# A change to a kernel

A Trainium2 kernel in raw Bass. Each change is traced through the code before it is run; then its result is given, and at the end why.

## The inputs

From the reference program:

~~~python
D_MODEL = 1024
BATCH = 1
SEQ = 2048
DEPTH = 1
D_MIX = D_MODEL
HEAD_DIM = 64
W_A = D_MIX // 4
W_B = D_MIX // 4
W_C = D_MIX - W_A - W_B
N_HEADS_A = W_A // HEAD_DIM
N_Q_HEADS = W_C // HEAD_DIM
GQA_GROUP = 4
N_KV_HEADS = N_Q_HEADS // GQA_GROUP
KV_W = N_KV_HEADS * HEAD_DIM
CHUNK = 128
CONV_WIDTH = 31
CONV_PAD = CONV_WIDTH // 2
WINDOW = 128
BLOCK = 128
N_BUCKETS = 32
MAX_DISTANCE = 128
LN_EPS = 1e-5
NEG_INF = -1e30
DEEPNORM_ALPHA = (2 * DEPTH) ** 0.25
DEEPNORM_BETA = (8 * DEPTH) ** -0.25
SPLITS = (W_A, W_A, W_A,
          W_B, W_B, W_B,
          W_C, KV_W, KV_W, W_C)
D_IN = 3 * W_A + 3 * W_B + 2 * W_C + 2 * KV_W
ATTN_WIDTH = 3 * D_MODEL // 4
N_ATTN_HEADS = ATTN_WIDTH // HEAD_DIM
CONV_WIDTH_2 = D_MODEL - ATTN_WIDTH
MIX_WIDTH = ATTN_WIDTH + CONV_WIDTH_2
IN_WIDTH = 4 * ATTN_WIDTH + 4 * CONV_WIDTH_2
CONV_K = 3
DILATED_PATTERNS = ((128, 1), (512, 4), (2048, 16))
ROPE_THETA = 10000.0
NORM_EPS = 1e-6
_drawn_inputs = setup_inputs
def setup_inputs(seed=0):
    out = dict(first_inputs(seed))
    for name, value in second_inputs(seed + 1).items():
        if name != "x":
            out[name + "_2"] = value
    return out
def setup_inputs(seed=0):
    import zlib
    import numpy as np
    out = dict(_drawn_inputs(seed))
    spreads = {}
    factors = {'gmlp_ln_g': 7.308,
     'gmlp_ln_b': 8.0,
     'b_spatial': 3.601,
     'conv_b': 8.0,
     'conv_ln_g': 6.17,
     'conv_ln_b': 8.0,
     'attn_sink': 64.0,
     'rel_bias': 3.238,
     'norm_pre_g_2': 3.735,
     'norm_post_g_2': 46.444}
    for name, (base, spread) in spreads.items():
        noise = np.random.default_rng([zlib.crc32(name.encode()), seed]).standard_normal(out[name].shape)
        drawn = base * np.exp(spread * noise) if base else spread * noise
        out[name] = __import__('jax').numpy.asarray(drawn.astype(out[name].dtype))
    for name, factor in factors.items():
        out[name] = (out[name] * factor).astype(out[name].dtype)
    return out
~~~

## The kernel

This version passes the check below. Parts that the changes do not touch are left out, as marked.

~~~python
import concourse.bass as bass
from concourse import mybir
F32 = mybir.dt.float32
FR = mybir.dt.float32r
FH = mybir.dt.float16
BF = mybir.dt.bfloat16
ALU = mybir.AluOpType
ACT = mybir.ActivationFunctionType
S, D = 2048, 1024
NT = S // 128
NEG = -1e30
LN_EPS = 1e-5
RMS_EPS = 1e-6
DEEPNORM = 2 ** 0.25
PATTERNS = (1, 4, 16)
PSCALE = 1024.0
# ... lines 17 to 36 left out
        for sem, n in flat(after):
# ... lines 38 to 40 left out
    def do(self, fn, *after, sem=None, by=1):
        self.wait(*after)
        ins = fn(self.eng)
        if sem is None:
            return None
        ins.then_inc(sem.h, by)
        return sem.bump(by)
class Ring:
    def __init__(self, bufs, sems=None):
        self.bufs, self.sems = bufs, sems
        self.free = [[] for _ in bufs]
        self.i = -1
    def take(self):
        self.i = (self.i + 1) % len(self.bufs)
        free, self.free[self.i] = self.free[self.i], []
        return self.i, self.bufs[self.i], free
def two_block_program(nc, A, out, ctx, stack):
    pe, act, dve, pool, sp = (Queue(e) for e in (nc.tensor, nc.scalar, nc.vector, nc.gpsimd, nc.sync))
    queues = (pe, act, dve, pool, sp)
    sems = []
# ... lines 61 to 70 left out
    d_st, d_ev, d_lo, d_mx, d_nm, d_pt, d_cv = (sem("dve_" + n) for n in ("st", "ev", "lo", "mx", "nm", "pt", "cv"))
    g_pw, g_w, g_el = (sem("pool_" + n) for n in ("pw", "w", "el"))
    m_first, m_const = sem("dma_first"), sem("dma_const")
    slot_sems = {}
    def slots(name, n):
        if name not in slot_sems:
            slot_sems[name] = [sem(f"dma_{name}{i}") for i in range(n)]
        return slot_sems[name]
# ... lines 79 to 85 left out
    def sb(name, shape, dt=F32, scope=ctx):
        return scope.enter_context(nc.sbuf_tensor(name, shape, dt))
# ... lines 88 to 92 left out
        def take(self):
            self.i = (self.i + 1) % len(self.ids)
            b = self.ids[self.i]
            free, bank_free[b] = bank_free[b], []
            return b, banks[b], free
# ... lines 98 to 132 left out
    class Norm:
# ... lines 134 to 142 left out
        def fetch(self, g):
            tiles = []
            for t in range(4):
                i, x, free = self.xs.take()
                r = (4 * g + t) * 128
                tiles.append((i, x, sp.do(lambda e: e.dma_start(x[:], self.src[r:r + 128, :]), free, sem=self.xs.sems[i], by=16)))
            self.fetched = tiles
# ... lines 150 to 194 left out
    class Weights:
        def __init__(self, tag, scope, w, n=2, width=256):
# ... lines 197 to 200 left out
        def load(self, cols, fast=False):
            i, raw, free = self.raw.take()
            at = 0
            for c, n in cols:
                t = sp.do(lambda e, raw=raw, at=at, c=c, n=n: e.dma_start(raw[:, :, at:at + n], self.w[:, :, c:c + n]),
                          free, sem=self.raw.sems[i], by=16)
                at += n
            j, hb, hfree = self.hi.take()
            hi, lo = hb[:], self.lo[j][:]
            (q1_, s1_), (q2_, s2_) = ((act, a_hi), (dve, d_lo)) if fast else ((pool, g_w), (pool, g_w))
            t_h = q1_.do(lambda e: copy_hi(q1_)(e, hi, raw[:]), t, hfree, sem=s1_)
            t_l = q2_.do(lambda e: e.tensor_tensor(lo, raw[:], f(hi), ALU.subtract), t_h, hfree, sem=s2_)
            self.raw.free[i] = [t_l]
            return j, hi, lo, t_l
# ... lines 215 to 223 left out
    class Dense:
        def __init__(self, weights, xh, xl, bk):
            self.w, self.xh, self.xl, self.bk, self.loaded = weights, xh, xl, bk, []
        def load(self, chunk, fast=False):
            self.loaded.append((chunk, self.w.load(chunk[0], fast)))
# ... lines 229 to 255 left out
        def run(self, chunks, then=None):
            order = list(chunks) + ([then] if then else [])
            if not self.loaded:
                self.load(order[0])
            for n, c in enumerate(chunks):
                if n + 1 < len(order):
                    self.load(order[n + 1])
                chunk, w = self.loaded.pop(0)
                assert chunk is c
                for g in range(4):
                    self.group(chunk, w, g)
        def run_with_norm(self, norm, first, second, then):
            norm.scale(0)
            self.load(first, fast=True)
            for g in range(4):
                t = norm.turn(g, self.bk)
                if g == 0:
                    self.load(second, fast=True)
                if g < 3:
                    norm.fetch(g + 1)
                    norm.scale(g + 1)
# ... lines 277 to 283 stand in the diff
        return list(flat(x if isinstance(x, list) else [x]))
    class Stage:
        def __init__(self, tag, scope, n=3, t=2, halves=True):
            self.f = Ring([sb(f"{tag}s{i}", [128, 512], scope=scope) for i in range(n)], slots("sf", 4))
            halves = 2 if halves else 0
            self.h = Ring([sb(f"{tag}sh{i}", [128, 512], FR, scope=scope) for i in range(halves)], slots("sh", 2))
            self.l = Ring([sb(f"{tag}sl{i}", [128, 512], FR, scope=scope) for i in range(halves)], slots("sl", 2))
            self.t = Ring([sb(f"{tag}st{i}", [128, 512], scope=scope) for i in range(t)])
        def store(self, ring, i, buf, dst, src, after):
            t = sp.do(lambda e: e.dma_start(dst, src), after, sem=ring.sems[i], by=16)
# ... lines 294 to 304 left out
        def silu2(self, dst_of):
            def evacuate(bank, i, t):
                k, tb, tfree = self.t.take()
                t1 = act.do(lambda e: e.activation(tb[:], bank[:], ACT.Tanh, scale=0.5), t, tfree, sem=a_ev)
                j, buf, free = self.f.take()
                t2 = dve.do(lambda e: e.scalar_tensor_tensor(buf[:], tb[:], 1.0, bank[:], ALU.add, ALU.mult), t1, free, sem=d_ev)
                self.t.free[k] = [t2]
                dst, nat = dst_of(i)
                self.store(self.f, j, buf, dst, buf[:].rearrange("p (u c) -> p u c", u=2) if nat else buf[:], t2)
                return t2
            return evacuate
        def split(self, src, scale, t, hi_dst, lo_dst, shape=None):
# ... lines 317 to 319 left out
            t2 = dve.do(lambda e: e.scalar_tensor_tensor(lb[:], src, scale, f(hb[:]), ALU.mult, ALU.subtract), t1, lfree, sem=d_lo)
# ... lines 321 to 325 left out
    class Values:
        def __init__(self, tag, scope, tiles, heads, ones=False):
            self.nt, self.nh, self.ones = tiles, heads, ones
            self.o = Ring([sb(f"{tag}vo{i}", [128, tiles, heads, 194 if ones else 192], BF, scope=scope) for i in range(2)], slots("vo", 2))
            self.t_one = [pool.do(lambda e: e.memset(o[:, :, :, 64:66], 1.0), sem=g_el) for o in self.o.bufs] if ones else None
            self.r = Ring([sb(f"{tag}vr{i}", [128, 512], scope=scope) for i in range(2)])
        def split(self, bank, t, dst):
# ... lines 333 to 340 left out
            t2 = dve.do(lambda e: e.tensor_tensor(view(r[:]), view(bank[:]), part(0), ALU.subtract), t1, rfree, sem=d_lo)
            t3 = act.do(lambda e: e.activation(part(1), view(r[:]), ACT.Copy), t2, sem=a_hi)
            t4 = dve.do(lambda e: e.tensor_tensor(part(2), view(r[:]), part(1), ALU.subtract), t3, sem=d_lo)
# ... lines 344 to 347 left out
    ug = scratch("ug", [S, 256])
    yab = scratch("yab", [S, 512])
    sbg = scratch("sbg", [S, 256])
    scg = scratch("scg", [S, 512])
# ... lines 352 to 359 left out
    AU, AV, AG, BA, BB, BG, CQ, CK, CV, CG = 0, 256, 512, 768, 1024, 1280, 1536, 2048, 2176, 2304
    with stack() as sc:
# ... lines 362 to 365 left out
        mm = Dense(wts, xh, xl, bk)
# ... lines 367 to 371 left out
        with stack() as s2:
            stg = Stage("s0", s2, n=0, t=0)
# ... lines 374 to 380 left out
            def kv_evac(bank, i, t):
# ... lines 382 to 384 left out
                rows = slice(512 * (i - 4), 512 * (i - 4) + 512)
# ... lines 386 to 397 left out
        with stack() as s2:
            stg = Stage("s1", s2, halves=False)
# ... lines 400 to 403 left out
            def conv_chunk(c):
                state = {}
                def evacuate(bank, i, t):
# ... lines 407 to 411 left out
                        t1 = act.do(lambda e: e.activation(ain[:, cols], bank[:], ACT.Copy, scale=0.5), t, conv_state["free"], sem=a_ev)
# ... lines 413 to 416 left out
                    t2 = dve.do(lambda e: e.scalar_tensor_tensor(ain[:, cols], tb[:], 1.0, ain[:, cols], ALU.add, ALU.mult),
# ... lines 418 to 441 left out
            def bias_steps():
                ld = slots("ld", 8)
                t1 = sp.do(lambda e: e.dma_start(oneh[:], A["c_onehot"]), sem=ld[0], by=16)
                t2 = sp.do(lambda e: e.dma_start(relb[:], A["rel_bias"]), sem=ld[1], by=16)
                t3 = sp.do(lambda e: e.dma_start(mrow[:], A["c_window"]), sem=ld[2], by=16)
                t_fl = sp.do(lambda e: e.dma_start(flip[:], A["c_flip"]), sem=ld[3], by=16)
                yield
                b, bank, bfree = mm.bk.take()
                t4 = pe.do(lambda e: e.matmul(bank[0:8, :], relb[:], oneh[:], start=True, stop=True), bfree, t1, t2, sem=p_mm)
                t5 = dve.do(lambda e: e.tensor_tensor(mrow[:], bank[0:8, :], mrow[:], ALU.add), t4, t3, sem=d_ev)
                bank_free[b] = [t5]
                t6 = sp.do(lambda e: e.dma_start(toep, mrow[:]), t5, sem=ld[4], by=16)
                for h in range(8):
                    i, rev, free = brev.take()
                    src = bass.AP(toep.tensor, h * 512, [[1, 128], [1, 384]])
                    t7 = sp.do(lambda e: e.dma_start(rev[:], src), t6, free, sem=brev.sems[i], by=16)
# ... lines 458 to 464 left out
                    bout.free[j] = [sp.do(lambda e: e.dma_start(biasd[:, h, :], o[:]), t9, sem=bout.sems[j], by=16)]
# ... lines 466 to 473 left out
            def ug_chunk(c):
                def evacuate(bank, i, t):
# ... lines 476 to 483 left out
                    t2 = dve.do(lambda e: e.scalar_tensor_tensor(th, th, 1.0, view[:, :, 128:256], ALU.add, ALU.mult), t1, sem=d_ev)
                    t3 = dve.do(lambda e: e.scalar_tensor_tensor(o, th, 0.5, uu, ALU.mult, ALU.mult), t2, free, sem=d_ev)
                    stg.t.free[k] = [t3]
                    stg.store(stg.f, j, buf, ug[256 * i:256 * i + 256, 128 * c:128 * c + 128].rearrange("(u p) c -> p u c", p=128), o, t3)
# ... lines 488 to 490 left out
            av = [[(AV, 256)], "n", None]
            chunks = [conv0,
                      ([(CG, 256)], "n", with_late(stg.silu2(nat(scg, 0)))), ([(BG, 256)], "n", with_late(stg.silu2(nat(sbg, 0)))),
                      ([(BA + 128, 128), (BB + 128, 128)], "f", conv_chunk(1)),
                      ([(AU, 128), (AG, 128)], "n", with_late(ug_chunk(0))), ([(AU + 128, 128), (AG + 128, 128)], "n", with_late(ug_chunk(1)))]
            mm.run(chunks, av)
            some_late(99)
            phase_end()
        with stack() as s2:
# ... lines 500 to 508 stand in the diff
            rows_ = {n: sb("row" + n, [128, 256], scope=s2) for n in ("ag", "ab", "cg", "cb")}
            t_ws = sp.do(lambda e: e.dma_start(ws[:], A["w_spatial"][0].rearrange("h i j -> i h j")), sem=ld[0], by=16)
            for n, a in (("ag", "gmlp_ln_g"), ("ab", "gmlp_ln_b"), ("cg", "conv_ln_g"), ("cb", "conv_ln_b")):
                t_rows = sp.do(lambda e: e.dma_start(rows_[n][:], A[a][0].partition_broadcast(128)), sem=ld[1], by=16)
# ... lines 513 to 515 left out
                    try:
                        next(task)
                    except StopIteration:
                        tasks.remove(task)
            def with_tasks(evacuate, start=None):
# ... lines 521 to 527 stand in the diff
            def moments(src, after):
                k, (st, mv, rs), free = small.take()
                for u in range(2):
                    t = dve.do(lambda e: e.bn_stats(st[:, u, :], src[:, u, :]), after, free, sem=d_st)
                for u in range(2):
                    t = dve.do(lambda e: e.bn_aggr(mv[:, u, :], st[:, u, :]), t, sem=d_st)
                return k, mv, rs, rsqrt(rs[:, :, 0], mv[:, :, 1], LN_EPS, t)
            def normalise(dst, src, m, after):
                k, mv, rs, t_r = m
                for u in range(2):
                    t = dve.do(lambda e: e.tensor_scalar(dst[:, u, :], src[:, u, :], mv[:, u, 0:1], rs[:, u, :], ALU.subtract, ALU.mult),
                               t_r, after, sem=d_ev)
                small.free[k] = [t]
                return t
            def affine(v, gain, shift, after):
                wide = [128, 2, 256]
                t = pool.do(lambda e: e.tensor_tensor(v[:], v[:], rows_[gain][:].unsqueeze(1).to_broadcast(wide), ALU.mult), after, t_rows, sem=g_el)
                return pool.do(lambda e: e.tensor_tensor(v[:], v[:], rows_[shift][:].unsqueeze(1).to_broadcast(wide), ALU.add), t, sem=g_el)
            def spatial_weights():
                yield
                b, bank, bfree = mm.bk.take()
                pe.wait(bfree, t_ws)
                for h in range(4):
                    t = pe.do(lambda e: e.transpose(bank[:, 128 * h:128 * h + 128], ws[:, h, :], ident[:]), sem=p_tr if h == 3 else None)
                wflat = wsh[:].rearrange("p h i -> p (h i)")
                t1 = act.do(lambda e: e.activation(wflat, bank[:], ACT.Copy), t, sem=a_hi)
                t2 = dve.do(lambda e: e.tensor_tensor(wsl[:].rearrange("p h i -> p (h i)"), bank[:], f(wflat), ALU.subtract), t1, sem=d_lo)
# ... lines 555 to 568 stand in the diff
                yield
                b, bank, bfree = mm.bk.take()
                pe.wait(bfree, t_l, spatial_w)
                for h in range(4):
                    hs = slice(64 * h, 64 * h + 64)
                    t = products(bank[:, 128 * h:128 * h + 128], lambda _: (wsh[:, h, :], wsl[:, h, :]), lambda _: (vh[:, :, hs], vl[:, :, hs]), 1, p_mm)
                spatial_free[:] = [t]
                for h in range(4):
                    hs = slice(64 * h, 64 * h + 64)
                    t2 = dve.do(lambda e: e.scalar_tensor_tensor(
# ... lines 579 to 591 stand in the diff
                for q in range(4):
                    u, c = q // 2, q % 2
                    t = pe.do(lambda e: e.transpose(bank[:, 128 * q:128 * q + 128], y[:, c, 128 * u:128 * u + 128], ident[:]), sem=p_tr if q == 3 else None)
# ... lines 595 to 601 stand in the diff
                yield
                l, tb, tfree = stg.t.take()
                th = tb[:].rearrange("p (u c) -> p u c", u=2)
                t = act.do(lambda e: e.activation(th, v[:], ACT.Tanh, scale=0.5), t, tfree, sem=a_ev)
# ... lines 606 to 613 stand in the diff
                tasks.append(spatial(i, k, v, t1))
# ... lines 615 to 623 stand in the diff
    with stack() as s1:
        Y = sb("Y", [128, NT, 512], scope=s1)
        wo_hi, wo_lo = (sb("wo" + n, [128, 8, D], FR, scope=s1) for n in "hl")
        class OutWeights:
            def __init__(self, tag, scope, w, width, bufs, now=True):
                self.width, self.n = width, D // width
                self.w = w.rearrange("(t p) n -> p t n", p=128)
                self.raw = Ring([sb(f"{tag}R{i}", [128, 8, width], scope=scope) for i in range(bufs)], slots("ow", 4))
                self.loaded, self.bufs = [], bufs
                if now:
                    self.load_next(True)
            def load_next(self, ok):
                if ok:
                    for _ in range(self.bufs):
                        self.load()
            def load(self):
                c = len(self.loaded)
                if c < self.n:
                    i, r, free = self.raw.take()
                    cs = slice(self.width * c, self.width * c + self.width)
                    self.loaded.append((i, r, cs, sp.do(lambda e: e.dma_start(r[:], self.w[:, :, cs]), free, sem=self.raw.sems[i], by=16)))
            def split(self, hi, lo, qh_, qh_sem, ql_, ql_sem):
                self.hi, self.lo, done = hi, lo, []
                for c in range(self.n):
                    i, r, cs, t = self.loaded[c]
                    t1 = qh_.do(lambda e: copy_hi(qh_)(e, self.hi[:, :, cs], r[:]), t, sem=qh_sem)
                    done.append(ql_.do(lambda e: e.tensor_tensor(self.lo[:, :, cs], r[:], f(self.hi[:, :, cs]), ALU.subtract), t1, sem=ql_sem))
# ... lines 651 to 654 left out
        with stack() as sc:
            bias = sb("bias", [128, 8, 384], scope=sc)
            kT = [sb(f"kT{n}", [128, S], FR, scope=sc) for n in ("A", "B", "l")]
# ... lines 658 to 667 left out
            def load_queries(g):
                i, buf, free = qring.take()
                cols = slice(512 * g, 512 * g + 512)
                for hh in range(2):
                    for r in range(2):
                        src = (qh, ql)[hh ^ r][:, cols].rearrange("(j h p) s -> h p j s", h=2, p=64)[hh]
                        t_q = sp.do(lambda e: e.dma_start(f(buf[hh][64 * r:64 * r + 64, :, :]), src), free, sem=qring.sems[i], by=16)
# ... lines 675 to 691 left out
            def scores(n, h, qs):
# ... lines 693 to 703 left out
                m_ = qs["mx"]
                i, sm, free = smr.take()
                t2 = dve.do(lambda e: e.tensor_tensor_reduce(
                    sm[:, 0:w], bank[:, 0:w], bias[:, h, off:off + w], 1.0, nsink[:, h:h + 1], ALU.add, ALU.min, m_[:, 0, h:h + 1]),
                    t, t_ns, t_bias[h], free, qs["mxfree"], sem=d_mx)
                bank_free[b] = [t2]
                return {"n": n, "h": h, "t0": lo_t, "nk": hi_t - lo_t, "w": w, "qs": qs, "sm": (i, sm), "t_sm": t2}
            def exps(u):
                w, h, qs, (i, sm) = u["w"], u["h"], u["qs"], u["sm"]
                m_ = qs["mx"]
                k, pb, pfree = pr.take()
                t = act.do(lambda e: e.activation(
                    pb[:, 0:w], sm[:, 0:w], ACT.Exp, bias=m_[:, 0, h:h + 1], scale=-1.0, accum_out=m_[:, 2, h:h + 1]),
                    u["t_sm"], pfree, qs["mxfree"], sem=a_ex)
                smr.free[i] = [t]
                u["p"], u["t_p"] = (k, pb), t
                if h == 7:
                    qs["t_ex"] = t
                    t1 = dve.do(lambda e: e.tensor_tensor(m_[:, 3, :], sink[:], m_[:, 0, :], ALU.add), u["t_sm"], sem=d_nm)
                    qs["t_sink"] = act.do(lambda e: e.activation(m_[:, 4, :], m_[:, 3, :], ACT.Exp), t1, sem=a_ev)
            def turn1(u):
# ... lines 725 to 732 left out
                u["t_h"] = act.do(lambda e: e.activation(ph[:, 0:w], bank[:, 0:w], ACT.Copy, scale=PSCALE), t, pfree, sem=a_pt)
# ... lines 734 to 740 left out
            def gather(u):
                h, qs, (i, ph) = u["h"], u["qs"], u["ph"]
                pl = ptl[i]
                if h == 0:
                    qs["obank"] = obk.take()
                dst = qs["obank"][1][:, 64 * h:64 * h + 64]
                pe.wait(u["t_h"], u["t_l"], t_v[0:(u["t0"] + u["nk"] + 3) // 4], qs["obank"][2])
# ... lines 748 to 753 left out
                                  sem=p_o if last else None)
                pth.free[i] = [t]
                if h == 7:
                    finish(u["n"], t, qs)
            def finish(n, t, qs):
# ... lines 759 to 772 stand in the diff
                flight.insert(0, scores(*new) if new else None)
                old = flight[4] if len(flight) > 4 else None
                if old:
                    turn1(old)
                if len(flight) > 1 and flight[1]:
# ... lines 778 to 784 left out
            for n in range(NT):
# ... lines 786 to 789 left out
                mi, m_, mfree = mx.take()
                gi = gring.take()
                t_gate = sp.do(lambda e, n=n, g=gi[1]: e.dma_start(g[:], scg[128 * n:128 * n + 128, :]), gi[2], sem=gring.sems[gi[0]], by=16)
                qs = {"buf": qbuf[1], "t": qbuf[2], "mx": m_, "mxi": mi, "mxfree": mfree, "gate": gi, "t_gate": t_gate}
                for h in range(8):
                    step((n, h, qs))
                next(wo_split, None)
                if n % 4 == 3:
                    qring.free[qbuf[0]] = [qs["last"]]
            for _ in range(6):
                step(None)
            phase_end()
        with stack() as sc:
            yin = Ring([sb(f"yin{i}", [128, 512], scope=sc) for i in range(3)], slots("yin", 3))
            yt = Ring([[sb(f"yt{n}{i}", [128, 8, 128], FR, scope=sc) for n in "hl"] for i in range(3)])
            bc = {n: sb("bc" + n, [128, D], scope=sc) for n in ("g", "b", "pg", "pb")}
            xr = Ring([sb(f"xr{i}", [128, D], scope=sc) for i in range(5)], slots("xr", 5))
            xo = slots("xo", 5)
# ... lines 808 to 817 stand in the diff
                t_y = sp.do(lambda e: e.dma_start(yb[:], yab[128 * s_:128 * s_ + 128, :]), free, sem=yin.sems[i], by=16)
                k, xb, xfree = xr.take()
                t_x = sp.do(lambda e: e.dma_start(xb[:], x[128 * s_:128 * s_ + 128, :]), xfree, sem=xr.sems[k], by=16)
                return {"s": s_, "y": (i, yb, t_y), "x": (k, xb), "t_x": t_x}
            def residual(u):
                s_, (k, xb) = u["s"], u["x"]
                t = dve.do(lambda e: e.tensor_scalar(xb[:], xb[:], mu_in[:, s_:s_ + 1], rs_in[:, s_:s_ + 1], ALU.subtract, ALU.mult), u["t_x"], sem=d_ev)
                t = pool.do(lambda e: e.tensor_tensor(xb[:], xb[:], bc["g"][:], ALU.mult), t, t_g, sem=g_el)
                u["t_x"] = pool.do(lambda e: e.tensor_tensor(xb[:], xb[:], bc["b"][:], ALU.add), t, sem=g_el)
            def turn(u):
                i, yb, t_y = u["y"]
                j, (yh, yl), free = yt.take()
                for half in range(2):
# ... lines 831 to 838 left out
                    t2 = dve.do(lambda e: e.tensor_tensor(yl[:, ks, :], flat_bank, f(yh[:, ks, :]), ALU.subtract), t1, free, sem=d_lo)
# ... lines 840 to 843 left out
            def project(u):
                (j, yh, yl), (k, xb) = u["yt"], u["x"]
                pe.wait(u["t_yt"])
                for h in range(2):
# ... lines 848 to 851 left out
                    t_z = dve.do(lambda e: e.tensor_tensor(xb[:, cs], bank[:], xb[:, cs], ALU.add), t, u["t_x"], sem=d_ev)
                    bank_free[b] = [t_z]
                    t_s = dve.do(lambda e: e.bn_stats(st[:, k, 6 * h:6 * h + 6], xb[:, cs]), t_z, sem=d_st)
                yt.free[j] = [t]
                t_a = dve.do(lambda e: e.bn_aggr(mv[:, k, :], st[:, k, :]), t_s, sem=d_st)
                u["t_r"] = rsqrt(rs[:, k:k + 1], mv[:, k, 1:2], LN_EPS, t_a)
            def finish1(u):
                s_, (k, xb) = u["s"], u["x"]
                t = dve.do(lambda e: e.tensor_scalar(xb[:], xb[:], mv[:, k, 0:1], rs[:, k:k + 1], ALU.subtract, ALU.mult), u["t_r"], sem=d_ev)
# ... lines 861 to 867 stand in the diff
            for n in range(NT):
                if n + 1 < NT:
                    turn(row[n + 1])
                if n > 0:
                    finish1(row[n - 1])
                if n + 2 < NT:
                    residual(row[n + 2])
                project(row[n])
                if n + 3 < NT:
                    row.append(fetch(n + 3))
            finish1(row[-1])
            phase_end()
    w2 = A["w_in_2"]
# ... lines 881 to 889 left out
    with stack() as sc:
# ... lines 891 to 893 left out
        mm = Dense(wts, xh, xl, Banks([0, 1, 2, 3, 4, 5]))
# ... lines 895 to 907 left out
        with stack() as s2:
            stg = Stage("s2", s2, n=0)
# ... lines 910 to 913 left out
            t_rot = sp.do(lambda e: e.dma_start(rotm[:], A["c_rot"]), sem=ld[1], by=16)
            t_cs = sp.do(lambda e: e.dma_start(cosT[:], A["c_cos"]), sem=ld[0], by=16)
            t_cs = sp.do(lambda e: e.dma_start(sinT[:], A["c_sin"]), sem=ld[0], by=16)
            rbk = Banks([6, 7])
            rope_todo = []
            def rope_flush():
                while rope_todo:
# ... lines 921 to 924 left out
                    t3 = dve.do(lambda e: e.tensor_tensor(tb[:], rbank[:], sinT[:, c:c + 512], ALU.mult), t2, tfree, t_cs, sem=d_ev)
                    bank_free[rb] = [t3]
                    t4 = dve.do(lambda e: e.tensor_tensor(qb[:], qb[:], cosT[:, c:c + 512], ALU.mult), t2, t_cs, sem=d_ev)
                    t5 = dve.do(lambda e: e.tensor_tensor(qb[:], qb[:], tb[:], ALU.add), t3, t4, sem=d_ev)
# ... lines 929 to 949 left out
        with stack() as s2:
            stg = Stage("s3", s2)
# ... lines 952 to 956 left out
            def hc_chunk(c):
                state = {}
                def evacuate(bank, i, t):
# ... lines 960 to 963 left out
                        state[i] = act.do(lambda e: e.activation(uin[:, cols], bank[:], ACT.Copy), t, cs["free"], sem=a_ev)
                        return state[i]
                    t2 = dve.do(lambda e: e.tensor_tensor(uin[:, cols], bank[:], uin[:, cols], ALU.mult), t, state[i - 4], sem=d_cv)
                    if i == 7:
                        t3 = dve.do(lambda e: e.tensor_scalar(acc[:], uin[:, 0:S], cw2[:, c, 0:1], None, ALU.mult), t2, state["z"], sem=d_cv)
                        for m in range(1, 3):
                            t3 = dve.do(lambda e, m=m: e.scalar_tensor_tensor(acc[:], uin[:, m:m + S], cw2[:, c, m:m + 1], acc[:], ALU.mult, ALU.add),
# ... lines 971 to 975 left out
            def bg_chunk(c):
                state = {}
                def evacuate(bank, i, t):
# ... lines 979 to 985 left out
                    t2 = dve.do(lambda e: e.scalar_tensor_tensor(tb[:], tb[:], 1.0, bank[:], ALU.add, ALU.mult), t1, sem=d_cv)
                    t3 = dve.do(lambda e: e.scalar_tensor_tensor(tb[:], tb[:], 0.5, acc[:, cols], ALU.mult, ALU.mult), t2, state[i - 4], sem=d_cv)
                    t4 = stg.split(tb[:], 1.0, t3, c2h[128 * c:128 * c + 128, cols], c2l[128 * c:128 * c + 128, cols])
# ... lines 989 to 999 left out
    wp = OutWeights("wp", late_scope, A["w_out_2"], 256, 2, now=False)
    PW = 132
    kept = Ring([sb(f"kept{i}", [128, NT, PW], scope=late_scope) for i in range(2)])
# ... lines 1003 to 1006 left out
    combining = []
    y2_done = {}
    def combine(j, quarter, ki, own, t_own, final, delay, q_, q_sem, q_dma):
        for _ in range(delay):
            yield
        i, c, free = cm.take()
        rows, tiles = slice(512 * quarter, 512 * quarter + 512), slice(4 * quarter, 4 * quarter + 4)
        for n in range(2):
            t_c = sp.do(lambda e: e.dma_start(c[:, :, n, :], part[n][j][rows, :].rearrange("(t p) c -> p t c", p=128)),
                        free, pair_done[j], sem=cm.sems[i], by=16)
        k, g, gfree = gt.take()
        t_g = sp.do(lambda e: e.dma_start(g[:], sg2[rows, 128 * j:128 * j + 128].rearrange("(t p) c -> p t c", p=128)),
                    gfree, sem=gt.sems[k], by=16)
        w, (ce, cd), wfree = weights_ring.take()
        src = [own[:, tiles, :], c[:, :, 0, :], c[:, :, 1, :]]
# ... lines 1022 to 1044 stand in the diff
        t = q_.do(lambda e: e.tensor_tensor(N[0], N[0], N[1], ALU.add), tm, sem=q_sem)
        t = q_.do(lambda e: e.tensor_tensor(N[0], N[0], N[2], ALU.add), t, sem=q_sem)
        gv = g[:].rearrange("p t (h c) -> p t h c", h=2)
        t = q_.do(lambda e: e.tensor_tensor(gv, N[0], gv, ALU.mult), t, t_g, sem=q_sem)
        cm.free[i], weights_ring.free[w] = [t], [t]
        if final:
            kept.free[ki] = [t]
        gt.free[k] = [q_dma.do(lambda e: e.dma_start(y2[rows, 128 * j:128 * j + 128].rearrange("(t p) c -> p t c", p=128), g[:]),
                            t, sem=slots("yp" if q_dma is pool else "yo", 2)[k], by=16)]
        y2_done[j, quarter] = gt.free[k]
    def combine_on(most=4):
        for task in combining[:most]:
            try:
                next(task)
            except StopIteration:
                combining.remove(task)
    with stack() as sc:
# ... lines 1062 to 1070 left out
        def load_pair(j, parts=1):
            i, buf, free = qk.take()
            pair = {"i": i, "buf": buf, "t": [], "parts": parts}
            for c in range(parts):
                cols = slice(S // parts * c, S // parts * c + S // parts)
                sm_ = qk.sems[i] if parts == 1 else slots("qk0", parts)[c]
                for hh in range(2):
                    rows, own = slice(128 * j + 64 * hh, 128 * j + 64 * hh + 64), slice(64 * hh, 64 * hh + 64)
                    for r in range(2):
                        half = slice(64 * r, 64 * r + 64)
                        sp.do(lambda e: e.dma_start(f(buf[hh][half, cols]), (q2h, q2l)[hh ^ r][rows, cols]), free, sem=sm_, by=16)
                        yield pair
                        sp.do(lambda e: e.dma_start(f(buf[2 + hh][half, cols]), k2h[rows, cols]), sem=sm_, by=16)
                        yield pair
                    t = sp.do(lambda e: e.dma_start(f(buf[4 + hh][own, cols]), k2l[rows, cols]), sem=sm_, by=16)
# ... lines 1086 to 1089 left out
        for buf in qk.bufs:
            for hh in range(2):
                t_zero.append(pool.do(lambda e: e.memset(f(buf[4 + hh][64 - 64 * hh:128 - 64 * hh, :]), 0.0), sem=g_el))
# ... lines 1093 to 1105 left out
        def scores2(un):
# ... lines 1107 to 1122 left out
            if d == 1:
                if g == 0:
                    o["kept"] = kept.take()
                row, rfree = o["kept"][1][:, g, :], o["kept"][2]
            else:
                if g % 4 == 0:
                    o["ob"].append(ob.take())
                row, rfree = o["ob"][-1][1][:, g % 4, :], o["ob"][-1][2]
# ... lines 1131 to 1137 left out
        def exps2(u):
            i, sm = u["sm"]
            k, pb, pfree = pr.take()
            w, row = u["w"], u["row"]
            for hh in range(2):
                t = act.do(lambda e: e.activation(pb[:, hh, 0:w], sm[:, hh, 0:w], ACT.Exp, bias=row[:, 130 + hh:131 + hh], scale=-1.0),
                           u["t_sm"], pfree, sem=a_ex)
            smr.free[i] = [t]
            u["p"], u["t_p"] = (k, pb), t
        def turn2(u):
            nk, w = u["nk"], u["w"]
            k, pb = u["p"]
# ... lines 1150 to 1157 left out
            u["t_h"] = act.do(lambda e: e.activation(ph[:, 0:2 * w], bank[:, 0:2 * w], ACT.Copy, scale=PSCALE), t, pfree, sem=a_pt)
# ... lines 1159 to 1165 left out
        def gather2(u):
# ... lines 1167 to 1184 left out
            if g % 2 == 1:
                if d == 1:
                    rows, rfree = o["kept"][1][:, g - 1:g + 1, 0:130], o["kept"][2]
                else:
                    rows, rfree = o["ob"][g // 4][1][:, g % 4 - 1:g % 4 + 1, 0:130], o["ob"][g // 4][2]
                t5 = dve.do(lambda e: e.tensor_copy(rows, bank[:, 0:260].rearrange("p (g c) -> p g c", g=2)), t, rfree, sem=d_ev)
                bank_free[bnk] = [t5]
            if g % 4 == 3 and d > 1:
                x = part[PATTERNS.index(d) - 1][j]
                dst = (x.rearrange("(b p r) c -> r p b c", p=128, r=4)[g // 4] if d == 4 else
                       x.rearrange("(p r) c -> p r c", r=16)[:, g - 3:g + 1, :])
                k, buf, _ = o["ob"][g // 4]
                ob.free[k] = [sp.do(lambda e: e.dma_start(dst, buf[:]), t5, u["t_sm"], sem=ob.sems[k], by=16)]
                pair_done[j].append(ob.free[k])
            if g == 15:
# ... lines 1200 to 1210 stand in the diff
            flight.insert(0, scores2(new) if new else None)
            old = flight[4] if len(flight) > 4 else None
            if old:
                turn2(old)
            if len(flight) > 1 and flight[1]:
                exps2(flight[1])
            if old:
                rest2(old)
            if len(flight) > 6:
# ... lines 1220 to 1226 stand in the diff
            pair = next(loading)
        val, next_pair = load_values(0, 1), None
        for _ in loading:
            pass
        for n, (j, d) in enumerate(units):
            o = {"ob": []}
            nxt = None
            for g in range(16):
                step2((j, d, g, pair, val, o))
                combine_on()
# ... lines 1237 to 1244 stand in the diff
            if d == 16 and j + 1 < 6:
                assert next(loading, None) is None
# ... lines 1247 to 1252 stand in the diff
        combine_on(2)
        wp_split = wp.split(wp_hi, wp_lo, act, a_hi, dve, d_lo)
        for _ in range(2):
            next(wp_split)
        yn = Ring([sb(f"yn{i}", [128, 768], scope=sc) for i in range(3)], slots("yn", 3))
        yt2 = Ring([[sb(f"y2t{n}{i}", [128, 8, 128], FR, scope=sc) for n in "hl"] for i in range(3)], slots("y2", 3))
        pg = sb("pg2", [128, D], scope=sc)
        xr = Ring([sb(f"x2r{i}", [128, D], scope=sc) for i in range(3)], slots("xr", 5))
        yo_ = Ring([sb(f"yo{i}", [128, D], scope=sc) for i in range(3)], slots("out", 3))
        sq = sb("sq", [128, 512], scope=sc)
        ss_ = sb("ss", [128, 3, 4], scope=sc)
        t_pg = sp.do(lambda e: e.dma_start(pg[:], A["norm_post_g_2"].partition_broadcast(128)), sem=ld[0], by=16)
        tbk, mbk = Banks([0, 1, 2, 3]), Banks([4, 5, 6, 7])
        def fetch2(s_):
            while (5, s_ // 4) not in y2_done:
                combine_on(2)
            rows = slice(128 * s_, 128 * s_ + 128)
            i, yb, free = yn.take()
            t_y = sp.do(lambda e: e.dma_start(yb[:], y2[rows, :]), free, y2_done[5, s_ // 4], sem=yn.sems[i], by=16)
            j, (yh, yl), yfree = yt2.take()
            for dst, src in ((yh, c2h), (yl, c2l)):
                t_c = sp.do(lambda e: e.dma_start(f(dst[:, 6:8, :]), src[:, rows].rearrange("(c p) s -> p c s", p=128)), yfree, sem=yt2.sems[j], by=16)
            k, xb, xfree = xr.take()
            t_x = sp.do(lambda e: e.dma_start(xb[:], x1[rows, :]), xfree, sem=xr.sems[k], by=16)
            return {"rows": rows, "y": (i, yb, t_y), "yt": (j, yh, yl), "yfree": yfree, "t_c": t_c, "x": (k, xb, t_x)}
        def turn_out(u):
            (i, yb, t_y), (j, yh, yl) = u["y"], u["yt"]
            for k0, n in ((0, 4), (4, 2)):
# ... lines 1281 to 1287 left out
                t2 = dve.do(lambda e: e.tensor_tensor(yl[:, ks, :], view, f(yh[:, ks, :]), ALU.subtract), t1, u["yfree"], sem=d_lo)
# ... lines 1289 to 1292 left out
        def project2(u):
# ... lines 1294 to 1297 left out
            for h in range(2):
                b, bank, bfree = mbk.take()
                pe.wait(bfree, wp.done[h])
# ... lines 1301 to 1306 left out
            t1 = dve.do(lambda e: e.tensor_tensor(ss_[:, o_, 2:3], ss_[:, o_, 0:1], ss_[:, o_, 1:2], ALU.add), t_q, ofree, sem=d_st)
# ... lines 1308 to 1310 left out
        def finish2(u):
            o_, ybuf, ofree, bks, t_r = u["out"]
            k, xb, t_x = u["x"]
            for b, bank, cs_ in bks:
                t2 = dve.do(lambda e: e.scalar_tensor_tensor(
                    ybuf[:, cs_], bank[:], ss_[:, o_, 3:4], pg[:, cs_], ALU.mult, ALU.mult), t_r, t_pg, ofree, sem=d_ev)
                bank_free[b] = [t2]
            t3 = pool.do(lambda e: e.tensor_tensor(ybuf[:], ybuf[:], xb[:], ALU.add), t2, t_x, sem=g_el)
            xr.free[k] = [t3]
            yo_.free[o_] = [sp.do(lambda e: e.dma_start(out[0, u["rows"], :], ybuf[:]), t3, sem=yo_.sems[o_], by=16)]
        row = [fetch2(0)]
        for _ in wp_split:
# ... lines 1323 to 1381 left out
~~~

## The check

Each version is built for the chip and then run in the instruction-level simulator with its race detector on. The run must end, and the outputs must be finite and agree with the reference within bounds. A version can fail by a data race, a semaphore race, a deadlock, NaN or inf, wrong values, a read of memory that it has not written, or a refusal by the build. The simulator fills memory that was never written with NaN and refuses most reads of bytes that still belong to an earlier tile. The race detector takes semaphore waits and drains, with what follows from them, as order. Queue order serves between TensorE's matmuls and transposes, except in the row-tile case below; on another engine it does not order a compute instruction's write after an earlier compute instruction's read, whatever the distance. It also counts as data races, when nothing orders them, two engines on one PSUM bank and 32-partition quadrant, reads included; two matmuls from different row tiles of one tiling mode into one bank and quadrant; and two Pool instructions in which different Q7 cores both read or both write the same 16 partitions, the cores being counted from each operand's start partition. A wait on an engine's compute instruction covers its earlier compute instructions. Most reads of SBUF or PSUM bytes last written under another tensor's name are refused, padding included.

## Change 1, to the kernel above

~~~diff
--- before.py
+++ after.py
@@ -277,7 +277,7 @@
                 if g > 0:
                     self.group(*self.loaded[1], g - 1)
                 self.group(*self.loaded[0], g, t)
-            self.load(then)
+            self.load(then, fast=True)
             self.group(*self.loaded[1], 3)
             self.loaded = self.loaded[2:]
     def flat_list(x):
@@ -500,9 +500,11 @@
             stg = Stage("s5", s2, n=2, halves=False)
             ld = slots("ld", 8)
             vbuf = Ring([sb(f"mv{i}", [128, 2, 256], scope=s2) for i in range(3)])
+            cbuf = Ring([sb("mc", [128, 2, 256], scope=s2)])
             vh, vl = sb("mvh", [128, 2, 256], FR, scope=s2), sb("mvl", [128, 2, 256], FR, scope=s2)
-            gate = Ring([sb(f"mg{i}", [128, 2, 256], scope=s2) for i in range(3)], slots("mg", 3))
-            ycol = Ring([sb(f"my{i}", [128, 2, 256], scope=s2) for i in range(2)], slots("my", 2))
+            sgate = Ring([sb("mu", [128, 2, 256], scope=s2)], slots("mu", 1))
+            cgate = Ring([sb(f"mg{i}", [128, 2, 256], scope=s2) for i in range(2)], slots("mg", 2))
+            ycol = Ring([sb(f"my{i}", [128, 2, 256], scope=s2) for i in range(1)], slots("my", 1))
             small = Ring([[sb(f"m{n}{i}", [128, 2, w], scope=s2) for n, w in (("st", 6), ("mv", 2), ("rs", 1))] for i in range(4)])
             ws = sb("ws", [128, 4, 128], scope=s2)
             wsh, wsl = sb("wsh", [128, 4, 128], FR, scope=s2), sb("wsl", [128, 4, 128], FR, scope=s2)
@@ -521,7 +523,7 @@
                 def both(bank, i, t):
                     tasks_on()
                     r = evacuate(bank, i, t)
-                    if start:
+                    if start and start(i):
                         tasks.append(start(i))
                     return r
                 return both
@@ -555,14 +557,14 @@
                 bank_free[b] = [t2]
                 spatial_w.append(t2)
             def spatial(i, k, v, t_v):
-                n, g, gfree = gate.take()
                 rows = slice(256 * i, 256 * i + 256)
-                t_g = sp.do(lambda e: e.dma_start(g[:], ug[rows, :].rearrange("(u p) c -> p u c", p=128)), gfree, sem=gate.sems[n], by=16)
                 m = moments(v, t_v)
                 yield
                 t = normalise(v, v, m, None)
                 t = affine(v, "ag", "ab", t)
                 yield
+                n, g, gfree = sgate.take()
+                t_g = sp.do(lambda e: e.dma_start(g[:], ug[rows, :].rearrange("(u p) c -> p u c", p=128)), gfree, sem=sgate.sems[n], by=16)
                 t_h = act.do(lambda e: e.activation(vh[:], v[:], ACT.Copy), t, spatial_free, sem=a_hi)
                 t_l = dve.do(lambda e: e.tensor_tensor(vl[:], v[:], f(vh[:]), ALU.subtract), t_h, spatial_free, sem=d_lo)
                 vbuf.free[k] = [t_l]
@@ -579,13 +581,13 @@
                         g[:, :, hs], bank[:, 128 * h:128 * h + 128].rearrange("p (u d) -> p u d", u=2), bs[:, h:h + 1], g[:, :, hs], ALU.add, ALU.mult),
                         t, t_g, sem=d_ev)
                 bank_free[b] = [t2]
-                gate.free[n] = [sp.do(lambda e: e.dma_start(yab[rows, 0:256].rearrange("(u p) c -> p u c", p=128), g[:]), t2, sem=gate.sems[n], by=16)]
+                sgate.free[n] = [sp.do(lambda e: e.dma_start(yab[rows, 0:256].rearrange("(u p) c -> p u c", p=128), g[:]), t2, sem=sgate.sems[n], by=16)]
             def conv_branch(i):
                 j, y, yfree = ycol.take()
                 rows = slice(256 * i, 256 * i + 256)
                 t_y = sp.do(lambda e: e.dma_start(y[:], ycv[:, rows].rearrange("(c p) s -> p c s", p=128)), yfree, sem=ycol.sems[j], by=16)
-                n, g, gfree = gate.take()
-                t_g = sp.do(lambda e: e.dma_start(g[:], sbg[rows, :].rearrange("(u p) c -> p u c", p=128)), gfree, sem=gate.sems[n], by=16)
+                n, g, gfree = cgate.take()
+                t_g = sp.do(lambda e: e.dma_start(g[:], sbg[rows, :].rearrange("(u p) c -> p u c", p=128)), gfree, sem=cgate.sems[n], by=16)
                 yield
                 b, bank, bfree = mm.bk.take()
                 pe.wait(bfree, t_y)
@@ -595,7 +597,7 @@
                 ycol.free[j] = [t]
                 view = bank[:].rearrange("p (u c) -> p u c", u=2)
                 m = moments(view, t)
-                k, v, vfree = vbuf.take()
+                k, v, vfree = cbuf.take()
                 t = normalise(v, view, m, vfree)
                 bank_free[b] = [t]
                 t = affine(v, "cg", "cb", t)
@@ -606,8 +608,8 @@
                 t1 = dve.do(lambda e: e.scalar_tensor_tensor(v[:], th, 1.0, v[:], ALU.add, ALU.mult), t, sem=d_ev)
                 stg.t.free[l] = [t1]
                 t1 = dve.do(lambda e: e.scalar_tensor_tensor(g[:], v[:], 0.25, g[:], ALU.mult, ALU.mult), t1, t_g, sem=d_ev)
-                vbuf.free[k] = [t1]
-                gate.free[n] = [sp.do(lambda e: e.dma_start(yab[rows, 256:512].rearrange("(u p) c -> p u c", p=128), g[:]), t1, sem=gate.sems[n], by=16)]
+                cbuf.free[k] = [t1]
+                cgate.free[n] = [sp.do(lambda e: e.dma_start(yab[rows, 256:512].rearrange("(u p) c -> p u c", p=128), g[:]), t1, sem=cgate.sems[n], by=16)]
             def av_evac(bank, i, t):
                 k, v, free = vbuf.take()
                 t1 = act.do(lambda e: e.activation(v[:].rearrange("p u c -> p (u c)"), bank[:], ACT.Gelu_apprx_tanh), t, free, sem=a_ev)
@@ -615,9 +617,9 @@
                 return t1
             def nat5(dst, c):
                 return lambda i: (stg.natural(dst, c, i), True)
-            av[2] = with_tasks(av_evac)
+            av[2] = with_tasks(av_evac, lambda i: conv_branch(i - 4) if i >= 4 else None)
             tasks.append(spatial_weights())
-            mm.run([av, ([(CG + 256, 256)], "n", with_tasks(stg.silu2(nat5(scg, 256)), conv_branch))])
+            mm.run([av, ([(CG + 256, 256)], "n", with_tasks(stg.silu2(nat5(scg, 256)), lambda i: conv_branch(i + 4) if i < 4 else None))])
             while tasks:
                 tasks_on()
             phase_end()
@@ -759,14 +761,14 @@
                 m_, b, bank = qs["mx"], *qs["obank"][:2]
                 t3 = dve.do(lambda e: e.tensor_tensor(m_[:, 2, :], m_[:, 2, :], m_[:, 4, :], ALU.add), qs["t_sink"], qs["t_ex"], sem=d_nm)
                 t4 = dve.do(lambda e: e.reciprocal(m_[:, 3, :], m_[:, 2, :]), t3, sem=d_nm)
+                t4 = dve.do(lambda e: e.tensor_scalar(m_[:, 3, :], m_[:, 3, :], 0.5 / PSCALE, None, ALU.mult), t4, sem=d_nm)
                 yv = Y[:, n, :].rearrange("p (h d) -> p h d", h=8)
                 t5 = dve.do(lambda e: e.tensor_tensor(yv, bank[:].rearrange("p (h d) -> p h d", h=8),
                                                       m_[:, 3, :].unsqueeze(2).to_broadcast([128, 8, 64]), ALU.mult), t4, t, sem=d_ev)
                 bank_free[b] = [t5]
                 mx.free[qs["mxi"]] = [t5]
                 i, g, gfree = qs["gate"]
-                t6 = dve.do(lambda e: e.scalar_tensor_tensor(Y[:, n, :], Y[:, n, :], 0.5 / PSCALE, g[:], ALU.mult, ALU.mult),
-                            t5, qs["t_gate"], sem=d_ev)
+                t6 = pool.do(lambda e: e.tensor_tensor(Y[:, n, :], Y[:, n, :], g[:], ALU.mult), t5, qs["t_gate"], sem=g_el)
                 gring.free[i] = [t6]
             flight = []
             def step(new):
@@ -808,10 +810,6 @@
             st = sb("stP", [128, 5, 12], scope=sc)
             mv = sb("mvP", [128, 5, 2], scope=sc)
             rs = sb("rsP", [128, 5], scope=sc)
-            for n, a in (("g", A["ln_in_g"]), ("b", A["ln_in_b"]), ("pg", A["post_ln_g"]), ("pb", A["post_ln_b"])):
-                t_bc = sp.do(lambda e: e.dma_start(bc[n][:], a.partition_broadcast(128)), sem=ld[0], by=16)
-            t_g = pool.do(lambda e: e.tensor_scalar(bc["g"][:], bc["g"][:], DEEPNORM, None, ALU.mult), t_bc, sem=g_el)
-            t_g = pool.do(lambda e: e.tensor_scalar(bc["b"][:], bc["b"][:], DEEPNORM, None, ALU.mult), t_bc, sem=g_el)
             tbk, mbk = Banks([0, 1, 2, 3]), Banks([4, 5, 6, 7])
             def fetch(s_):
                 i, yb, free = yin.take()
@@ -861,7 +859,12 @@
                 t = pool.do(lambda e: e.tensor_tensor(xb[:], xb[:], bc["pg"][:], ALU.mult), t, sem=g_el)
                 t = pool.do(lambda e: e.tensor_tensor(xb[:], xb[:], bc["pb"][:], ALU.add), t, sem=g_el)
                 xr.free[k] = [sp.do(lambda e: e.dma_start(x1[128 * s_:128 * s_ + 128, :], xb[:]), t, sem=xo[k], by=16)]
-            row = [fetch(n) for n in range(3)]
+            row = [fetch(0)]
+            for n, a in (("g", A["ln_in_g"]), ("b", A["ln_in_b"]), ("pg", A["post_ln_g"]), ("pb", A["post_ln_b"])):
+                t_bc = sp.do(lambda e: e.dma_start(bc[n][:], a.partition_broadcast(128)), sem=ld[0], by=16)
+            t_g = pool.do(lambda e: e.tensor_scalar(bc["g"][:], bc["g"][:], DEEPNORM, None, ALU.mult), t_bc, sem=g_el)
+            t_g = pool.do(lambda e: e.tensor_scalar(bc["b"][:], bc["b"][:], DEEPNORM, None, ALU.mult), t_bc, sem=g_el)
+            row += [fetch(1), fetch(2)]
             residual(row[0])
             residual(row[1])
             turn(row[0])
@@ -1022,23 +1025,25 @@
         m = [x[:, :, 130:132] for x in src]
         heads = [x[:, :, 0:130].rearrange("p t (h c) -> p t h c", h=2) for x in src]
         M, E = ce[:, 3], [ce[:, n] for n in range(3)]
-        for _ in range(5 if q_ is pool else 3):
+        for _ in range(4 if q_ is pool else 3):
             yield
         t = dve.do(lambda e: e.tensor_tensor(M, m[0], m[1], ALU.min), t_c, t_own, wfree, sem=d_st)
         t = dve.do(lambda e: e.tensor_tensor(M, M, m[2], ALU.min), t, sem=d_st)
         for n in range(3):
-            t1 = dve.do(lambda e: e.tensor_tensor(E[n], M, m[n], ALU.subtract), t, sem=d_st)
+            t1 = q_.do(lambda e: e.tensor_tensor(E[n], M, m[n], ALU.subtract), t, sem=q_sem)
         yield
         t = act.do(lambda e: e.activation(ce[:, 0:3], ce[:, 0:3], ACT.Exp), t1, sem=a_ev)
         yield
         for n in range(3):
-            t1 = dve.do(lambda e: e.tensor_tensor(cd[:, n], E[n], heads[n][:, :, :, 64], ALU.mult), t, sem=d_st)
-        t = dve.do(lambda e: e.tensor_tensor(M, cd[:, 0], cd[:, 1], ALU.add), t1, sem=d_st)
-        t = dve.do(lambda e: e.tensor_tensor(M, M, cd[:, 2], ALU.add), t, sem=d_st)
+            t1 = q_.do(lambda e: e.tensor_tensor(cd[:, n], E[n], heads[n][:, :, :, 64], ALU.mult), t, sem=q_sem)
+        t = q_.do(lambda e: e.tensor_tensor(M, cd[:, 0], cd[:, 1], ALU.add), t1, sem=q_sem)
+        t = q_.do(lambda e: e.tensor_tensor(M, M, cd[:, 2], ALU.add), t, sem=q_sem)
+        yield
         t = dve.do(lambda e: e.reciprocal(M, M), t, sem=d_st)
-        t = dve.do(lambda e: e.tensor_scalar(M, M, 0.5, None, ALU.mult), t, sem=d_st)
+        yield
+        t = q_.do(lambda e: e.tensor_scalar(M, M, 0.5, None, ALU.mult), t, sem=q_sem)
         for n in range(3):
-            t1 = dve.do(lambda e: e.tensor_tensor(cd[:, n], E[n], M, ALU.mult), t, sem=d_st)
+            t1 = q_.do(lambda e: e.tensor_tensor(cd[:, n], E[n], M, ALU.mult), t, sem=q_sem)
         yield
         N = [h[:, :, :, 0:64] for h in heads]
         tm = [q_.do(lambda e: e.tensor_tensor(N[n], N[n], cd[:, n].unsqueeze(3).to_broadcast([128, 4, 2, 64]), ALU.mult), t1, sem=q_sem) for n in range(3)]
@@ -1200,11 +1205,13 @@
                 vr.free[vi] = [t]
                 if d == 1:
                     owned[j] = (o["kept"][0], o["kept"][1], [t5, u["t_sm"]])
-                if d == 16:
+                if d == 16 and j < 5:
                     qk.free[pair["i"]] = [o["last_s"]]
-                    ki, own, t_own = owned[j]
                     for quarter in range(4):
-                        combining.append(combine(j, quarter, ki, own, t_own, quarter == 3, 9 * quarter if j < 5 else 0, *((pool, g_el, pool) if j < 5 else (dve, d_ev, sp))))
+                        combining.append(combine(j, quarter, *owned[j], quarter == 3, 9 * quarter, pool, g_el, pool))
+            if j == 5 and d == 1 and g % 4 == 3:
+                combining.append(combine(j, g // 4, o["kept"][0], o["kept"][1], [t5, u["t_sm"]], False, 0,
+                                         *((pool, g_el, pool) if g < 15 else (dve, d_ev, sp))))
         owned = {}
         flight = []
         def step2(new):
@@ -1220,7 +1227,7 @@
                 done = flight.pop()
                 if done:
                     gather2(done)
-        units = [(j, d) for j in range(6) for d in PATTERNS]
+        units = [(j, d) for j in range(6) for d in (PATTERNS if j < 5 else PATTERNS[::-1])]
         t_mask = sp.do(lambda e: e.dma_start(mask2[:], A["c_mask2"]), sem=ld[0], by=16)
         loading = load_pair(0, 4)
         for _ in range(10):
@@ -1237,8 +1244,8 @@
                 if g == 6 and n + 1 < len(units):
                     nxt = load_values(*units[n + 1])
                 if g == 7 and d == 1:
-                    wp.load_next(j == 5)
                     loading = load_pair(j + 1) if j + 1 < 6 else iter(())
+                wp.load_next((j, d, g) == (5, 4, 0))
                 if (g + 16 * PATTERNS.index(d) if d < 16 else 0) >= 8 and g % 2 == 0:
                     next_pair = next(loading, None) or next_pair
             val = nxt
@@ -1247,6 +1254,7 @@
                 pair = next_pair
         for _ in range(6):
             step2(None)
+            combine_on()
         phase_end()
     with stack() as sc:
         wp_hi, wp_lo = (sb("wp" + n, [128, 8, D], FR, scope=sc) for n in "hl")
~~~

### Trace

1. The hunks in order.
 - `run_with_norm`: the split of `then` moves from Pool (`g_w`) to ACT/DVE (`a_hi`, `d_lo`).
 - s5 buffers: before, vbuf 3 + gate 3 + ycol 2. After, vbuf 3 + cbuf 1 + sgate 1 + cgate 2 + ycol 1. Semaphores are `mu` 1, `mg` 2, `my` 1.
 - `with_tasks`: `start(i)` may return None.
 - `spatial`, `conv_branch`: new rings, and a later take of the spatial gate.
 - `av[2]` and `mm.run`: conv branches start at i=4..7 of AV and at i=0..3 of CG.
 - `finish`: 0.5/PSCALE goes into `m_[:,3,:]`, and the gate multiply moves to Pool.
 - Output phase: the `bc` loads move behind `fetch(0)`.
 - `combine`: small ops move to `q_`; yields change.
 - `gather2`: for j=5 the combines are appended per four g of d=1, and the order of patterns for j=5 is reversed.
 - Pair loop: `wp.load_next` at (5,4,0); `combine_on()` in the drain.

2. `self.load(then, fast=True)`. `t_l` is the returned token whichever engines run the split, and raw is freed by `t_l`, which waits `t_h`. Both copies are SBUF to SBUF. Closed.

3. Space in s5: eight [128,2,256] F32 buffers before and eight after, so no growth. Slot semaphores fall from five to four.

4. Does a one-slot ring get taken before its previous user has set `free`? `Ring.take` empties the list, so the host-side order matters. Spatial(i) is appended at call i: moments at i+1, affine at i+2, `sgate.take()` at i+3, free at i+4. Spatial(i+1) takes at i+4, behind it in the task list. The same order already protects `vh` through `spatial_free[:] = [t]`. The head of the task loop is left out; the retained `spatial_free` use needs the same list order. vbuf slot i%3 is freed at i+3 by `vbuf.free[k] = [t_l]`, before `evacuate` of i+3 takes it, because `both` calls `tasks_on()` first.

5. Conv branch c: segment 1 takes ycol and cgate, segment 2 frees ycol and takes cbuf, segment 3 frees cbuf and cgate. Consecutive branches are one call apart, also from AV i=7 to CG i=0. ycol and cbuf are handed over within one call, older task first. cgate slot c%2 is needed by c+2 exactly when c runs segment 3. The indices are i-4 for 4..7 and i+4 for 0..3, so 0..7 once each. `start(i)` is called twice, but an unstarted generator issues nothing. Banks: each task frees its bank in the segment that takes it. Closed.

6. `finish`. `t4` now scales `m_[:,3,:]` in place behind the reciprocal's token, and `t5` waits the new `t4`. Pool multiplies Y by g, both SBUF, legal for Pool, behind `t5` and `t_gate`. `gring.free` holds the Pool token. Y is read in the next phase, after `phase_end()`, whose body is left out. The product is unchanged up to rounding.

7. `bc` loads: `t_g` is bound before `residual(row[0])`. Four DMAs share `ld[0]`, and `t_bc` is the last total, which needs all four complete. `finish1` uses Pool behind `t_g`. Closed.

8. `combine` arithmetic on Pool. DVE computes M after `t_c, t_own, wfree`; Pool waits its token before E; ACT waits Pool's last E. The M adds wait `t1`, which covers the earlier Pool reads of M. The reciprocal waits Pool, and Pool waits the reciprocal. Operands are SBUF views of [128,4,2]. Ordering inside one task closes.

9. How long does a task hold its slots? On Pool the yields after the takes are 4 + 1 (after E) + 1 (after Exp) + 1 (after adds) + 1 (after reciprocal) + 1 (after the last cd) = 9. Slots taken at call 1 are freed at call 10. The old count was 5+3 = 8, freed at call 9.

10. For j<5 the delay is `9 * quarter`: quarter q takes at call 9q+1 and frees at 9q+10, when q+1 takes behind it. The last frees at call 37. `flight` gives a lag of six steps, so j=4 is appended at step 5 of pair 5 and its call 37 is at step 41.

11. Pair 5 runs d=16, 4, 1, so (5,1,g) has index 32+g and its gather runs at step 38+g.
 - g=3: appended and first advanced at step 41, behind j=4's last call. Frees at step 50.
 - g=7: takes at 45, frees at 54.
 - g=11: takes at 49.
 - g=15: takes at 53.
 The new `combine_on()` inside `for _ in range(6)` makes calls at steps 48 to 53, so quarters 2 and 3 do get advanced there, under the default `most=4`.

12. How many slots are there? The definitions of `cm`, `gt` and `weights_ring` are left out. The store uses `slots("yp" if q_dma is pool else "yo", 2)[k]` with k from `gt.take()`. No printed line creates those names with more entries, and the passing version cycled through every slot of `gt`, so the printed call shows two. It also fits the old tail, where `combine_on(2)` kept at most two undelayed tasks open.

13. With two `gt` slots, quarter 0 holds slot a from 41 to 50 and quarter 1 holds slot b from 45 to 54. j=4's last quarter held b and released it at 41, which is in time. At step 49 the list is [q0, q1, q2]. q0 runs call 9, only the 0.5 scale and the last `cd` products. Then q2 runs `k, g, gfree = gt.take()`, gets slot a, and receives an empty list because q0's take emptied it and `gt.free[k] = [...]` has not run.

14. q2 issues `sp.do(lambda e: e.dma_start(g[:], sg2[rows, ...]), gfree, ...)` with no wait for q0. At step 50 q0 issues on Pool `e.tensor_tensor(gv, N[0], gv, ALU.mult)` on the same bytes, waiting `t` of its own adds and its own older `t_g`, then stores g. Could `pair_done[5]` order them? Those tokens are the stores of d=16 and d=4, issued before either task. Could SP's queue order them? The Trainium skill says DMAs are ordered only by a wait on the completion semaphore, not by queue. The DMA write and Pool's read and write of g stay unordered.

15. q3 at step 53 takes slot b while q1 frees it only at 54: the same overlap. Two unordered loads on one `gt.sems[k]` also expose a semaphore hazard, and the skill warns that DMAs in flight sharing a semaphore can satisfy each other's waits. The gate contents could be a later quarter's rows, so finite wrong values are a downstream effect.

16. Remaining places: pair 5's `kept` is never taken again, so `final=False` costs nothing. `pair_done[5]` is complete when g=3 of d=1 is gathered. `wp.load_next` fires once, at (5,4,0). The `loading` assertion is reached only for j<5.

17. The fault is fixed by the host-side schedule: a hold of nine calls against a spacing of eight with two slots. The unordered access to the gate buffer is expected first as a data race, with a semaphore race on the same slot as the nearest alternative. The remaining doubt is the hidden ring definitions.

Verdict before the run: it fails with a data race (chance of passing: 14 in 100).

### Result

The version failed with a data race.

~~~text
RaceCondition: Single-core race (core 0)
WRITE(cm0) without proper synchronization with prior op READ(cm0) which is Pool instruction #606, but this WRITE is only synchronized with Pool instructions through #603. The current op is SDMA packets on HWDGE queue of SP (qSPDynamicHW) engines 0,1,2,3,4,5,6,7,8,9,10,11,12,13,14,15 (#761 on engine 0).
Prior Instruction I-32191 :  PL TensorTensor out=[dt.float32@ce0_set+8:[[32, 128], [1, 8]]] in=[dt.float32@ce0_set+24:[[32, 128], [1, 8]], dt.float32@cm0_set+130:[[1056, 128], [264, 4], [1, 2]]] op=AluOpType.subtract  update:S[pool_el]++1
Current Instruction I-32387 :  SP DMACopy out=[dt.float32@cm0_set:[[1056, 128], [264, 4], [1, 132]]] in=[dt.float32@scr_part0_5_set+135168:[[132, 128], [16896, 4], [1, 132]]] queue=qSPDynamicHW mode=Copy oob_is_err=True cce_op=AluOpType.bypass single_packet=False ant_dge_precooked=True  update:S[dma_cm0]+=16
~~~

## Trying a fix

Step 13 found it, on `gt`; the message shows its twin on `cm`. I-32387 loads quarter 2 (135168 = 1024 × 132) into `cm0`; Pool #606 is quarter 0's `E[1]` read. A repair must end the hold within eight calls, freeing `cm`, `gt` and `weights_ring` together.

~~~diff
--- before.py
+++ after.py
@@ -1026,5 +1026,5 @@
         heads = [x[:, :, 0:130].rearrange("p t (h c) -> p t h c", h=2) for x in src]
         M, E = ce[:, 3], [ce[:, n] for n in range(3)]
-        for _ in range(4 if q_ is pool else 3):
+        for _ in range(3):
             yield
         t = dve.do(lambda e: e.tensor_tensor(M, m[0], m[1], ALU.min), t_c, t_own, wfree, sem=d_st)
~~~

Pool tasks now hold their slots for eight calls: quarter 0 from 41 to 49, quarter 1 from 45 to 53. The older task runs first in each call, so quarters 2 and 3 receive its release tokens. Earlier pairs keep a spacing of nine. No buffer is added. The risk is a second fault in the unseen tail, where quarters 2 and 3 now cross `phase_end()` half done. Chance of passing: 86 in 100.

The patched version passed the check.

The run confirms the one-line patch in the simulator; the patched version was not run on a chip. It cures the fault: quarters 0 and 1 store their tokens at steps 49 and 53, just before quarters 2 and 3 take the slots. The eight-call bound rests on two slots, inferred from left-out definitions. One call between loads and first use is given up. A shorter hold was not the only repair, as the try had it: a one-call delay for quarters 2 and 3 would likely serve too, untried.

## Why change 1 failed

The rule is in the code: `Ring.take` protects a slot only if its holder has already stored `free`. Before the change, delays of nine calls exceeded the hold of eight for the earlier pairs, and pair 5's tasks ran two at a time under `combine_on(2)`.

A chip could be harmed too. In the failing version quarter 0's later products read and write cm0 in place, and nothing orders quarter 2's load after them. By the Trainium skill's page "The Big Picture", engines synchronize only through semaphores, and SP waits on none for those products.

The trace in hindsight. The verdict before the run was right. Steps 9, 11 and 13 decided it, and they hold: a slot freed nine calls after its take, against a spacing of eight, with two slots.

Steps 13 and 14 followed the gate buffer `g`. The message names `cm0`, taken earlier in the same segment.

Step 12 inferred two slots from left-out definitions. Quarters 0 and 2 sharing cm0 fits that count. Step 4 leaned on the left-out head of the task loop, and the patched version's pass settles it for the simulator.

Step 15's second overlap, quarter 3 on quarter 1's slot at step 53, and its shared-semaphore hazard are absent from the patched version. There quarter 1 ends in the same call, ahead of quarter 3 in the list.

To carry over. When generator tasks share a ring whose `free` list is stored at their end, compare the calls from take to free with the calls between two takes of the same slot (an equal count serves only where the holder runs first in the call), and check that the number of tasks between their take and their free never exceeds the slots. Recount this when yields, start points or drain calls change.
